# A change to a kernel

A Trainium2 kernel in Tile. Each change is traced through the code before it is run; then its result is given, and at the end why.

## The inputs

From the reference program:

~~~python
D_MODEL = 1024
BATCH = 1
SEQ = 2048
DEPTH = 2
DEC_BATCH = 1
DEC_SEQ = 64
PAST_LEN = 256
CHUNK = 64
HEAD_DIM = 64
N_HEADS_A = 16
N_KV_A = 2
WINDOW_A = 128
PAST_CHUNKS_A = WINDOW_A // CHUNK
N_HEADS_B = 16
PAST_CHUNKS_B = 8
REL_CLIP_B = 128
T5_BUCKETS = 32
T5_MAX_DIST = 128
WIDTH_A = N_HEADS_A * HEAD_DIM
WIDTH_B = N_HEADS_B * HEAD_DIM
IN_A = 2 * WIDTH_A + 2 * N_KV_A * HEAD_DIM
IN_B = 2 * WIDTH_B + 2 * N_HEADS_B * HEAD_DIM
EPS = 1e-6
NEG_INF = -1e30
kernel_name = 'hybrid_streaming_swa_sink_chunkband_step'
_drawn_inputs = setup_inputs
def setup_inputs(seed: int = 0) -> dict:
    key = jax.random.key(seed)
    ks = jax.random.split(key, 20)
    f32 = jnp.float32
    la = min(WINDOW_A, PAST_LEN)
    lb = min(PAST_CHUNKS_B * CHUNK, PAST_LEN)
    nrm = lambda k, shape, s=1.0: (jax.random.normal(k, shape, f32) * s).astype(f32)
    return {
        'x_prompt': nrm(ks[0], (BATCH, SEQ, D_MODEL)),
        'x_sample': nrm(ks[1], (DEC_BATCH, DEC_SEQ, D_MODEL)),
        'cache_k_a': nrm(ks[2], (DEC_BATCH, la, N_KV_A, HEAD_DIM)),
        'cache_v_a': nrm(ks[3], (DEC_BATCH, la, N_KV_A, HEAD_DIM)),
        'cache_k_b': nrm(ks[4], (DEC_BATCH, lb, N_HEADS_B, HEAD_DIM)),
        'cache_v_b': nrm(ks[5], (DEC_BATCH, lb, N_HEADS_B, HEAD_DIM)),
        't5_table': nrm(ks[6], (T5_BUCKETS, N_HEADS_A), 0.3),
        'norm_a': 1.0 + nrm(ks[7], (D_MODEL,), 0.02),
        'w_in_a': nrm(ks[8], (D_MODEL, IN_A), D_MODEL ** -0.5),
        'q_norm_a': 1.0 + nrm(ks[9], (HEAD_DIM,), 0.02),
        'k_norm_a': 1.0 + nrm(ks[10], (HEAD_DIM,), 0.02),
        'sinks_a': nrm(ks[11], (N_HEADS_A,), 0.5),
        'w_out_a': nrm(ks[12], (WIDTH_A, D_MODEL), WIDTH_A ** -0.5),
        'norm_b': 1.0 + nrm(ks[13], (D_MODEL,), 0.02),
        'w_in_b': nrm(ks[14], (D_MODEL, IN_B), D_MODEL ** -0.5),
        'q_norm_b': 1.0 + nrm(ks[15], (HEAD_DIM,), 0.02),
        'k_norm_b': 1.0 + nrm(ks[16], (HEAD_DIM,), 0.02),
        'rel_bias_b': nrm(ks[17], (N_HEADS_B, 2 * REL_CLIP_B + 1), 0.3),
        'w_out_b': nrm(ks[18], (WIDTH_B, D_MODEL), WIDTH_B ** -0.5),
    }
def setup_inputs(seed=0):
    import zlib
    import numpy as np
    out = dict(_drawn_inputs(seed))
    spreads = {}
    factors = {'t5_table': 2.804,
     'norm_a': 2.834,
     'q_norm_a': 8.0,
     'sinks_a': 64.0,
     'norm_b': 2.726,
     'q_norm_b': 8.0,
     'rel_bias_b': 4.377}
    for name, (base, spread) in spreads.items():
        noise = np.random.default_rng([zlib.crc32(name.encode()), seed]).standard_normal(out[name].shape)
        drawn = base * np.exp(spread * noise) if base else spread * noise
        out[name] = __import__('jax').numpy.asarray(drawn.astype(out[name].dtype))
    for name, factor in factors.items():
        out[name] = (out[name] * factor).astype(out[name].dtype)
    return out
~~~

## The kernel

This version passes the check below. Parts that the changes do not touch are left out, as marked.

~~~python
import math
from contextlib import ExitStack
import concourse.bass as bass
import concourse.tile as tile
from concourse import mybir
from concourse.masks import make_identity
from concourse._compat import with_exitstack
F32 = mybir.dt.float32
F32R = mybir.dt.float32r
AF = mybir.ActivationFunctionType
ALU = mybir.AluOpType
AX = mybir.AxisListType
P = 128
D = 1024
KC = 8
SEQ = 2048
TS = 64
TOK = SEQ + TS
UT = 256
NU = SEQ // UT
NT = SEQ // P
NO = 8
OT = TOK // NO
HD = 64
CA = 128
CB = 256
EPS = 1e-6
BIG = 1e30
VL = 383
WB = 3
XB = 3
XR = 5
XN = 7
EARLY = 3
MORE = 4.7
WN = 15
WP = 5
AVG_A = 5.02
AL, AP_ = 0.7, 4
BL, BP_ = 1.8, 4
FR = 0.6
KEEP = [1, 1] + [0] * (NU - 1)
PACE_B = 2.45
PACE_S = 2.9
QY = 1
QS = 0
NS = 4
DT = 256
ATTENTION = {
    "p", "ph", "pl", "q1", "G", "gt", "o1", "pa", "pb", "sq", "f", "nm", "sm", "VT", "VS",
}
AHEAD = 2
# ... lines 53 to 86 left out
):
    nc = tc.nc
    cp = ctx.enter_context(tc.tile_pool(name="cp", bufs=1))
    sb = ctx.enter_context(tc.tile_pool(name="sb", bufs=2))
    attention = ExitStack()
    at = attention.enter_context(tc.tile_pool(name="at", bufs=1, reuse_waits="tile"))
    pp = ctx.enter_context(tc.tile_pool(name="pp", bufs=2, space=bass.MemoryType.PSUM))
    dr = ctx.enter_context(tc.tile_pool(name="dr", bufs=1, space=bass.MemoryType.DRAM))
    uid = [0]
    def const(shape, name, dt=F32):
        return cp.tile(shape, dt, tag=name, name=name)
    def t(tag, shape, bufs=2, dt=F32):
        uid[0] += 1
        pool = at if tag in ATTENTION else sb
        return pool.tile(shape, dt, tag=tag, name=f"{tag}_{uid[0]}", bufs=bufs)
    def lasting(shape, name, dt=F32):
        return at.tile(shape, dt, tag=name, name=name, bufs=1)
    def psum(tag, cols, bufs, pool=None):
        uid[0] += 1
        return (pool or pp).tile([P, cols], F32, tag=tag, name=f"{tag}_{uid[0]}", bufs=bufs)
# ... lines 107 to 127 left out
    held = {}
    def constants():
        load(qkg, qk_gain)
        load(sink, sinks.partition_broadcast(P))
        load(tab[:32], t5_table)
        held["oh"] = oh = t("row", [P, VL], 2)
        load(oh[:32, :VL], t5_onehot)
        load(kgr, k_gain_row.partition_broadcast(P))
        nc.vector.tensor_scalar(qsc, qkg[:, 0:2], -1.0, 1.0, op0=ALU.mult, op1=ALU.mult)
        nc.vector.tensor_scalar(ksc, qkg[:, 2:4], HD ** 0.5, 1.0, op0=ALU.mult, op1=ALU.mult)
        nc.vector.tensor_scalar(nsink, sink, -1.0, 1.0, op0=ALU.mult, op1=ALU.mult)
        nc.vector.tensor_scalar(kgr, kgr, HD ** 0.5, 1.0, op0=ALU.mult, op1=ALU.mult)
    vec = dr.tile([2, 16, VL], F32, tag="vec", name="vec")
    skew = dr.tile([2, 16, P, VL], F32, tag="skew", name="skew")
    def behind(x, anchor):
        tc.add_manual_dep(
            x, anchor.name,
            mybir.DependencyInfo(mybir.DependencyClass.NoSync, mybir.DependencyReason.DATA),
            reason="order",
        )
    def bias_vectors_a():
        oh = held["oh"]
        ps = psum("tp", 512, 1)
        nc.tensor.matmul(ps[:16, :VL], tab[:32, :16], oh[:32, :VL], start=True, stop=True)
        held["va"] = va = t("row", [P, VL], 2)
        nc.vector.tensor_scalar(va[:16, :VL], ps[:16, :VL], -1.0, 1.0, op0=ALU.mult, op1=ALU.mult)
    def bias_vectors_b():
        held["vb"] = vb = t("res", [P, 2 * OT], 2)
        vr = t("res", [P, 2 * OT], 2)
        load(vr[:16, :257], rel_rev)
        nc.vector.memset(vb[:16, 0:127], 0.0)
        nc.vector.tensor_scalar(
            vb[:16, 127:383], vr[:16, 0:256], vr[:16, 0:1], -1.0, op0=ALU.subtract, op1=ALU.mult
        )
    def keep(layer):
        store(vec[layer], held[("va", "vb")[layer]][:16, :VL])
    def spread(layer, q):
        for h in range(4 * q, 4 * q + 4):
            row = t("row", [P, VL], 2)
            ld = load(row, vec[layer, h].partition_broadcast(P))
            st = store(skew[layer, h], row)
            if layer or q:
                behind(ld.ins, held["last"])
                behind(st.ins, held["last"])
    BT = lasting([P, 3 * 640], "BT")
# ... lines 173 to 202 left out
    def copy_caches(i):
        dst, src, n = (
            (ka_s, ck_a_rows[0], 64), (va_s, ck_a_rows[1], 64),
            (kb_s, ck_b_rows[0], 192), (vb_s, ck_b_rows[1], 192),
        )[i]
        behind(store(dst[0:n, :], src[64 : 64 + n, :]).ins, held["last"])
# ... lines 209 to 211 left out
    og = [dr.tile([P, KC, TOK], F32, tag=n, name=n) for n in ("oga", "ogb")]
    x1 = dr.tile([P, KC, TOK], F32, tag="x1", name="x1")
    xs = dr.tile([P, 2 * KC * TOK], F32, tag="xsa", name="xsa")
    xo = dr.tile([P, 4 * NU + 1, 8 * P], F32, tag="xo", name="xo")
    class Item:
        pass
    class Background:
        def __init__(self):
            self.queue, self.anchors, self.cost, self.lazy = [], {}, 0.0, False
        def put(self, cost, fn, urgent=False, lazy=False):
            it = Item()
            it.fn, it.cost, it.urgent = fn, cost, urgent
            if urgent:
                self.queue.insert(sum(q.urgent for q in self.queue), it)
            else:
                self.queue.append(it)
            self.cost += cost
            if not (self.lazy or lazy):
                self.run(it)
            return it
        def anchor(self, *instructions):
            for r in instructions:
                self.anchors[r.ins.engine] = r.ins
        def run(self, it):
            if it.fn is None:
                return
            fn, it.fn = it.fn, None
            self.queue.remove(it)
            self.cost -= it.cost
            traced = nc.cur_bb.bb.instructions
            start = len(traced)
            fn()
            for x in traced[start:]:
                a = self.anchors.get(x.engine)
                if a is not None and self.lazy:
                    tc.add_manual_dep(
                        x, a.name,
                        mybir.DependencyInfo(mybir.DependencyClass.NoSync, mybir.DependencyReason.DATA),
                        reason="background",
                    )
        def drain(self, budget):
            while self.queue and budget > 0:
                budget -= self.queue[0].cost
                self.run(self.queue[0])
        def share(self, least, parts):
            self.drain(max(least, self.cost / parts))
    bg = Background()
    def load_weights(g, *specs, small=-1):
        chunks, raws = [], []
        for src, C in specs:
            J = 512 // C
# ... lines 263 to 265 left out
        def fetch():
            c = len(raws)
            if c < len(chunks):
                src, C, J, _ = chunks[c]
                if spare and c % 2 and c > WB:
                    raw = t("p", [P, 640], 3)[:, :512]
                else:
                    raw = t("wraw", [P, 512], WB)
                rv = raw.rearrange("p (k c) -> p k c", k=J)
                held["w"] = load(rv, src).ins
                raws.append(rv)
        def split(i, w):
            def fn():
                _, C, J, k0 = chunks[i]
                rv = raws[i]
                if i == small:
                    w.h, w.l = ([t("ev", [P, 256], 4, F32R) for _ in range(2)] for _ in range(2))
                    for e in range(2):
                        split_to(w.h[e], w.l[e], rv[:, 0, 256 * e : 256 * e + 256])
                    fetch()
                    return
                w.h = wh = t("wh", [P, J, C], WN, F32R)
                w.l = wl = t("wl", [P, J, C], WN, F32R)
                if g is None:
                    nc.scalar.copy(wh, rv)
                    nc.vector.tensor_tensor(wl, rv, wh.bitcast(F32), op=ALU.subtract)
                else:
                    for j in range(J):
                        s = gain[:, g, k0 + j : k0 + j + 1]
                        r = nc.scalar.activation(wh[:, j, :], rv[:, j, :], AF.Identity, scale=s)
                        if C == 256:
                            held["wh"] = r.ins
                        nc.vector.scalar_tensor_tensor(
                            wl[:, j, :], rv[:, j, :], s, wh[:, j, :].bitcast(F32),
                            op0=ALU.mult, op1=ALU.subtract,
                        )
                fetch()
# ... lines 303 to 311 left out
        def emit(m=len(chunks)):
            while len(raws) < min(WB + spare, len(chunks)):
                fetch()
            for _ in range(min(m, len(todo))):
                i, w = todo.pop(0)
                w.item = bg.put(0.66, split(i, w), lazy=filler.n > 0)
        return ws, fetch, emit
    def weights_of(w, k):
        wt, j = w[k]
        bg.run(wt.item)
        return wt.h[:, j, :], wt.l[:, j, :]
    def weight_columns(w, k, c0, n):
        wt, j = w[k]
        bg.run(wt.item)
        if isinstance(wt.h, list):
            return tuple(a[c0 // 256][:, c0 % 256 : c0 % 256 + n] for a in (wt.h, wt.l))
        return tuple(a[:, j, c0 : c0 + n] for a in (wt.h, wt.l))
    def parts_of(xx, T, joint):
        if joint:
            return xx[:, : 4 * T].rearrange("p (k s) -> p k s", k=2), None
        v = xx[:, : 4 * T].rearrange("p (e k s) -> p e k s", e=2, k=2)
        return v[:, 0], v[:, 1]
    def load_act(src, o, T, squares=False, joint=False, lead=None, cache=None, cached=False):
# ... lines 335 to 337 left out
        def kept(c):
            return cache[:, o * 2 * KC + 4 * c * T : o * 2 * KC + 4 * (c + 1) * T]
        if cached:
            for c in range(4):
                xx = t("xx", [P, 4 * OT], XN, F32R)
                held["last"] = load(xx[:, : 4 * T].bitcast(F32), kept(c)).ins
                x.parts.append(parts_of(xx, T, joint))
            return x
        def fetch():
            c = len(raws)
            if c < 4:
                raw = t("xraw", [P, 2 * OT], XR)
                rv = raw[:, : 2 * T].rearrange("p (k s) -> p k s", k=2)
                held["last"] = load(rv, src[:, 2 * c : 2 * c + 2, o : o + T]).ins
                raws.append(rv)
        def split(c):
            def fn():
                if len(raws) <= c:
                    bg.run(x.squares[c - XB])
                rv = raws[c]
                xx = t("xx", [P, 4 * OT], XN, F32R)
                xh, xl = parts = parts_of(xx, T, joint)
                if joint:
                    nc.scalar.copy(xh[:, :, :T], rv)
                    nc.gpsimd.tensor_tensor(xh[:, :, T:], rv, xh[:, :, :T].bitcast(F32), op=ALU.subtract)
                else:
                    nc.scalar.copy(xh, rv)
                    nc.gpsimd.tensor_tensor(xl, rv, xh.bitcast(F32), op=ALU.subtract)
                x.parts.append(parts)
                if cache is not None:
                    store(kept(c), xx[:, : 4 * T].bitcast(F32))
                if not squares:
                    fetch()
            return fn
        def square(c):
            def fn():
                s2 = t("res", [P, 2 * OT], 2)[:, : 2 * T].rearrange("p (k s) -> p k s", k=2)
                sq = nc.scalar.activation(s2, raws[c], AF.Square)
                if lead is not None and c > 0:
                    behind(sq.ins, held["wh"])
                part = t("ev", [P, 256], 4)[:, : 2 * T if joint else T]
                nc.vector.tensor_tensor(part[:, :T], s2[:, 0], s2[:, 1], op=ALU.add)
                if x.sum:
                    nc.vector.tensor_tensor(x.sum[0][:, :T], x.sum[0][:, :T], part[:, :T], op=ALU.add)
                else:
                    x.sum.append(part)
                if joint and c == 3:
                    nc.vector.tensor_copy(x.sum[0][:, T:], x.sum[0][:, :T])
                fetch()
            return fn
        for _ in range(XB):
            fetch()
            if lead is not None:
                lead()
        for c in range(4):
            x.items.append(bg.put(0.52, split(c), lazy=lead is not None and c == 3))
            if squares:
                x.squares.append(bg.put(0.7, square(c), lazy=lead is not None and c > 0))
        return x
    rr = [const([P, NT + 1], f"rms{l}") for l in range(2)]
    kept = {}
    def sums_of(t0, n):
        u = t0 // UT
        if u not in kept:
            if u < 4:
                kept[u] = t("ev", [P, 256], 4)
            elif u < 6:
                kept[u] = t("row", [P, VL], 2)
            else:
                kept[u] = BT[:, 512 + UT * (u - 6) :]
        return kept[u][:, t0 % UT : t0 % UT + n]
    def add_squares(half, m, o, rv):
        s2 = [t("pa", [P, 384], 4)[:, :OT] for _ in range(2)]
        for k in range(2):
            nc.scalar.activation(s2[k], rv[:, k], AF.Square)
        def fn():
            if half or m == 3:
                nc.vector.tensor_tensor(s2[0], s2[0], s2[1], op=ALU.add)
            cut = (o // UT + 1) * UT
            for t0, t1 in ((o, cut), (cut, o + OT)):
                a, b = (s2[k][:, t0 - o : t1 - o] for k in range(2))
                acc = sums_of(t0, t1 - t0)
                if half or m == 3:
                    b = acc
                nc.vector.tensor_tensor(acc, a, b, op=ALU.add)
                if half == 1 and m == 3 and t0 == SEQ:
                    nc.vector.tensor_copy(sums_of(TOK, TS), sums_of(SEQ, TS))
        return fn
    def scales_of(t0, t1):
        ps = psum("o", 512, 1)
        w = t1 - t0
        for i in range(w):
            tok = (t0 + i) * P
            nc.tensor.matmul(ps[:, 2 * i : 2 * i + 2], sums_of(tok, P), ones, start=True, stop=True)
        v = t("f", [P, 16], 3)[:, :w]
        nc.vector.tensor_scalar(
            v, ps[:, : 2 * w].rearrange("p (i e) -> p i e", e=2)[:, :, 0], 1.0 / D, EPS, op0=ALU.mult, op1=ALU.add
        )
        nc.gpsimd.tensor_tensor(rr[1][:, t0:t1], v, mhalf[:, :w], op=ALU.pow)
    def token_scales(layer, unit, x, ps):
# ... lines 438 to 441 left out
        _, T, tiles = unit
        for i, (tt, t0, n) in enumerate(tiles):
            nc.tensor.matmul(ps[:, 2 * i : 2 * i + 2], part[:, i * P : (i + 1) * P], ones, start=True, stop=True)
        v = t("ms", [P, 4])
        w = len(tiles)
# ... lines 447 to 457 left out
        _, T, tiles = unit
# ... lines 459 to 477 left out
    def project_b(e, n, xc, w, res):
        ps = psum("pj", 512, 2)
        for k in range(KC):
            wh, wl = weights_of(w, k)
            if n < P:
                xk = xc.joint[:, k]
                if k == 0:
                    nc.tensor.matmul(ps, xk, wh, start=True, stop=False)
                nc.tensor.matmul(ps[:n], xk[:, :n], wl, start=False, stop=False)
                if k > 0:
# ... lines 488 to 499 left out
    SLOT = {n: i for i, n in enumerate(("A11", "A12", "A21", "A22"))}
    def operand(xx):
        v = xx[:, : 8 * P].rearrange("p (e k s) -> p e k s", e=2, k=4)
        return v[:, 0], v[:, 1]
    def load_b(unit, hp):
        u, T, tiles = unit
        x = Item()
        x.op, x.items = {}, []
        def cached(n, i):
            xx = t("xx", [P, 4 * OT], XN, F32R)
            held["last"] = load(xx[:, : 8 * P].bitcast(F32), xo[:, i]).ins
            return xx
        def split(xx, xh, xl, rv, i):
            nc.scalar.copy(xh, rv)
            nc.gpsimd.tensor_tensor(xl, rv, xh.bitcast(F32), op=ALU.subtract)
            store(xo[:, i], xx[:, : 8 * P].bitcast(F32))
        if T == TS:
# ... lines 517 to 519 left out
            raw = t("xraw", [P, 2 * OT], XR)[:, :512].rearrange("p (k s) -> p k s", k=8)
            held["last"] = load(raw, x1[:, :, SEQ:TOK]).ins
            def fn():
                xx = t("xx", [P, 4 * OT], XN, F32R)
                x.joint = v = xx[:, : 8 * P].rearrange("p (k s) -> p k s", k=8)
                split(xx, v[:, :, :TS], v[:, :, TS:], raw, 4 * NU)
            x.items.append(bg.put(0.52, fn))
            return x
        names = ("A11", "A12", "A21", "A22")
        raw = {}
        def raws():
            for e in range(2):
                for i in range(2):
                    r = t("xraw", [P, 2 * OT], XR)[:, :512].rearrange("p (k s) -> p k s", k=4)
                    held["last"] = load(r, x1[:, 4 * i : 4 * i + 4, u * UT + e * P : u * UT + e * P + P]).ins
                    raw["A%d%d" % (e + 1, i + 1)] = r
        def part(n, src):
            def fn():
                xx = t("xx", [P, 4 * OT], XN, F32R)
                xh, xl = operand(xx)
                split(xx, xh, xl, raw[src], 4 * u + SLOT[n])
                x.op[n] = xh, xl
            return fn
        if hp == 0:
            raws()
            x.items = [bg.put(0.52, part(n, n)) for n in names]
        else:
            for n in names:
                x.op[n] = operand(cached(n, 4 * u + SLOT[n]))
        return x
    def project(tile_, xc, w, C, res, ps=None):
        tt, t0, n = tile_
        ps = ps or psum("pj", 512, 2)
        for k in range(KC):
            wh, wl = weights_of(w, k)
            xh, xl = xc.parts[k // 2]
            if xl is None:
                if k == 0:
                    nc.tensor.matmul(ps[:, :C], xh[:, k % 2, :], wh, start=True, stop=False)
                nc.tensor.matmul(ps[:n, :C], xh[:, k % 2, :n], wl, start=False, stop=False)
                if k > 0:
# ... lines 561 to 592 left out
    def head_norm(n, src, whole=False):
        H = src.shape[1] // HD
        f = []
        def squares_whole():
            sq = t("sq", [P, 256], 2)
            f.append(t("f", [P, 16], 3)[:, :4])
            fv = f[0][:n, :H]
            nc.scalar.activation(sq[:n, : H * HD], src, AF.Square)
            nc.vector.tensor_reduce(fv, sq[:n, : H * HD].rearrange("p (h d) -> p h d", d=HD), axis=AX.X, op=ALU.add)
            nc.vector.tensor_scalar(fv, fv, HD * EPS, 1.0, op0=ALU.add, op1=ALU.mult)
            nc.gpsimd.tensor_tensor(fv, fv, mhalf[:n, :H], op=ALU.pow)
        def squares():
            sq = t("sq", [P, 256], 2)
            f.append(t("f", [P, 16], 3)[:, :4])
            fv = f[0][:n, :H]
            for h in range(H):
                c = slice(h * HD, (h + 1) * HD)
                nc.vector.tensor_tensor_reduce(
                    out=sq[:n, c], in0=src[:, c], in1=src[:, c], op0=ALU.mult, op1=ALU.add,
                    scale=1.0, scalar=HD * EPS, accum_out=fv[:, h : h + 1],
                )
            nc.gpsimd.tensor_tensor(fv, fv, mhalf[:n, :H], op=ALU.pow)
        def scale():
            fv = f[0][:n, :H]
            sv = src.rearrange("p (h d) -> p h d", d=HD)
            nc.vector.tensor_tensor(sv, sv, fv.unsqueeze(2).to_broadcast([n, H, HD]), op=ALU.mult)
        return [bg.put(0.15 * H, squares_whole if whole else squares, True), bg.put(0.1 * H, scale, True)]
    def gate(n, g):
        def fn():
            W = g.shape[1]
            e = t("sq", [P, 256], 2)
            nc.scalar.activation(e[:n, :W], g, AF.Tanh, scale=0.5)
            nc.vector.scalar_tensor_tensor(g, e[:n, :W], 1.0, g, op0=ALU.add, op1=ALU.mult)
        return [bg.put(0.3, fn)]
    def split_v(n, src, vt):
        sv = src.rearrange("p (h d) -> p h d", d=HD)
        nc.scalar.copy(vt[:n, :, 0:HD], sv)
        nc.gpsimd.tensor_tensor(vt[:n, :, HD:P], sv, vt[:n, :, 0:HD].bitcast(F32), op=ALU.subtract)
    def store_kv(layer, n, kn, v, kdst, vdst):
        def fn():
            ko = t("sq", [P, 256], 2)[:, : 2 * HD]
            nc.gpsimd.tensor_tensor(ko[:n], kn, kgr[:n, layer, :], op=ALU.mult)
            store(kdst, ko[:n])
            store(vdst, v)
        return bg.put(0.1, fn)
    KA = lasting([P, SEQ], "KA", F32R)
    KB = lasting([P, SEQ], "KB", F32R)
    VT = t("VT", [P, NT, 2, P], 1, F32R)
    KSA = lasting([P, CB + TS], "KSA", F32R)
    KSB = lasting([P, CB + TS], "KSB", F32R)
    VS = t("VS", [P, 3, 2, P], 1, F32R)
    def value_tiles():
        if "VB" not in held:
            held["VB"] = t("VT", [P, NT, 2 * HD], 1), t("VS", [P, 3, 2 * HD], 1)
        return held["VB"]
    def split_to(dst_hi, dst_lo, src, scale=None):
        if scale is None:
            a = nc.scalar.copy(dst_hi, src)
            b = nc.vector.tensor_tensor(dst_lo, src, dst_hi.bitcast(F32), op=ALU.subtract)
        else:
            a = nc.scalar.activation(dst_hi, src, AF.Identity, scale=scale)
            b = nc.vector.scalar_tensor_tensor(
                dst_lo, src, scale, dst_hi.bitcast(F32), op0=ALU.mult, op1=ALU.subtract
            )
        return a, b
# ... lines 658 to 676 left out
    def transpose(out, in_):
        n = in_.shape[0]
        nc.tensor.transpose(out, in_, ident[:n, :n])
# ... lines 680 to 682 left out
    def zero(x):
        nc.gpsimd.memset(x.bitcast(F32), 0.0)
    for q in Q2:
        zero(q[64:128])
    def low_queries():
        turn[0] += 1
        return Q2[turn[0] % 2]
    class Filler:
        def __init__(self):
            self.jobs, self.n, self.gen, self.done, self.total = [], -1, None, 0.0, 0.0
            self.attending = False
        def add(self, prefetch, weights, gen, early=True):
            j = Item()
            j.prefetch, j.weights, j.gen, j.early = prefetch, weights, gen, early
            self.jobs.append(j)
        def step(self):
# ... lines 699 to 722 left out
            if not self.attending:
                bg.drain(FR * c)
            return True
        def to(self, mark):
            while self.done < mark - 0.01 and self.step():
                pass
    filler = Filler()
    finished = {}
    def layer_a():
# ... lines 732 to 734 left out
        def add_unit(qd, place, unit):
# ... lines 736 to 742 left out
            def prefetch():
                lead = None
                if qd == 0 and u == 0:
                    (st.wkv, st.w[0]), lead, st.emit[0] = load_weights(0, (w_kv_a, 256), (w_qg_a[0], 512))
                cache = None if qd < KEEP[u] else xs
                sums = qd == 0 and u < 2
                if qd == 0 and u > 1:
                    row_scales(unit)
                st.x[qd, u] = x = load_act(x0, u * UT, T, sums, T == TS, lead, cache, qd > KEEP[u])
                if qd == 0 and u == 0:
                    constants()
                return x
            def weights(*m):
                if qd not in st.emit:
                    (st.w[qd],), _, st.emit[qd] = load_weights(0, (w_qg_a[qd], 512))
                st.emit[qd](*m)
                if qd == 0:
                    for q in st.x[0, 0].squares:
                        bg.run(q)
            def take_kv(it, ps):
                tt, t0, n = it.tile
                last = u == NU
                it.kv = pr = evacuate(0, tt, n, ps, 256, 0)
                kn, v = pr[:n, 0:128], pr[:n, 128:256]
                split_v(n, v, VS[:, 1] if last else VT[:, tt])
                it.knorm = head_norm(n, kn)
                if last:
                    it.knorm.append(store_kv(0, n, kn, v, ka_s[64:128, :], va_s[64:128, :]))
                elif tt == NT - 1:
                    it.knorm.append(store_kv(0, n, kn, v, ka_p, va_p))
            def take_qg(it, ps):
                tt, t0, n = it.tile
                it.pr, it.gate = evacuate(0, tt, n, ps, 512, 256)
                it.todo += head_norm(n, it.pr[:n, 0:256]) + gate(n, it.gate[:n])
                it.ready = True
            def both(gens):
                left, c = list(gens), [0.0] * len(gens)
                while left:
                    for g in list(left):
                        try:
                            yield next(g)
                        except StopIteration as e:
                            c[left.index(g)] = e.value
                            left.remove(g)
                return c
# ... lines 788 to 882 left out
        def queries(it, tp):
            n = it.tile[2]
            it.q1 = q1 = t("q1", [P, 4, P], 2, F32R)
            it.q2 = q2 = low_queries().rearrange("p (h s) -> p h s", h=4)
            d1 = [q1.rearrange("p (j e) s -> p j e s", e=2)[:, :, hh, :n] for hh in range(2)]
            d2 = [q2.rearrange("p (j e) s -> p j e s", e=2)[0:64, :, hh, :n] for hh in range(2)]
            src = [tp[r].rearrange("p (j s) -> p j s", j=2) for r in halves]
            for hh, rows in enumerate(halves):
                nc.scalar.activation(d1[hh][rows], src[hh], AF.Identity, scale=qsc[rows, 0:1])
            it.todo = []
            it.low = d1, d2, src
        def lows(it):
            d1, d2, src = it.low
            for hh, rows in enumerate(halves):
                nc.vector.scalar_tensor_tensor(
                    d2[hh], src[hh], qsc[rows, 0:1], d1[hh][rows].bitcast(F32),
                    op0=ALU.mult, op1=ALU.subtract,
                )
            for hh, rows in enumerate(halves):
                nc.vector.tensor_copy(d1[hh][halves[1 - hh]], d1[hh][rows].bitcast(F32))
        def scores(it):
# ... lines 904 to 914 left out
            K = (KA, KB)[kv]
            if u == NU:
                K = (KSA, KSB)[kv]
# ... lines 918 to 927 left out
            for h in range(4):
                if h % 2 == 0:
                    S = psum_a("sa", 512, 4)
                    Sv += [S[:, 0:256], S[:, 256:512]]
                nc.tensor.matmul(Sv[h][:n, :nk], it.q1[:, h, :n], keys_, start=True, stop=False)
                nc.tensor.matmul(Sv[h][:n, :nk], it.q2[:, h, :n], keys_, start=False, stop=True)
            it.nm = nm = t("nm", [P, 4], 3)
            it.sm = sm = t("sm", [P, 4], 3)
# ... lines 936 to 961 left out
        def values(it):
# ... lines 963 to 967 left out
            for c, (vt, kn) in enumerate(it.vts):
                PT = psum_a("sa", 512, 4)
# ... lines 970 to 975 left out
        def outputs(it):
# ... lines 977 to 979 left out
            O = psum("o", 512, 1)
# ... lines 981 to 992 left out
        def pipeline():
            N = len(items)
# ... lines 995 to 1018 left out
    def gate_t(GT, n):
        J = GT.shape[1]
        gt = t("gt", [P, 256], 1)
        gtv = gt[:, : J * n].rearrange("p (j s) -> p j s", j=J)
        nc.scalar.activation(gtv, GT, AF.Identity, scale=0.5)
        return gtv
    def finish_pairs(Ov, gtv, n, dst):
        J = gtv.shape[1]
        o1 = t("o1", [P, 256])
        o1v = o1[:, : J * n].rearrange("p (j s) -> p j s", j=J)
        for hh, rows in enumerate(halves):
            nc.scalar.copy(o1v[rows], Ov[64:128, :, hh, :])
        for hh, rows in enumerate(halves):
            nc.vector.tensor_tensor(o1v[rows], Ov[0:64, :, hh, :], o1v[rows], op=ALU.add)
        nc.gpsimd.tensor_tensor(o1v, gtv, o1v, op=ALU.mult)
        store(dst, o1v)
    def layer_b():
# ... lines 1036 to 1038 left out
        def add_unit(hp, unit):
# ... lines 1040 to 1042 left out
            its.append(it)
            last = u == NU
            cols = slice(2 * hp * HD, (2 * hp + 2) * HD)
            def prefetch():
                for j in range(NO):
                    assert finished["x1", j] == 2 or j * OT >= u * UT + T
                st.x[hp, u] = x = load_b(unit, hp)
                return x
            def weights(*m):
                if hp not in st.emit:
                    (st.w[hp],), _, st.emit[hp] = load_weights(1, (w_in_b[hp], 512))
                st.emit[hp](*m)
            def take_qk(e, pr):
                n = tiles[e][2]
                it.prs[e] = pr
                it.todo += head_norm(n, pr[:n, 0:256], True)
            def take_vg(e, v, g):
                tt, _, n = tiles[e]
                vb, vs = value_tiles()
                nc.gpsimd.tensor_copy(vs[:n, 2] if last else vb[:n, tt], v[:n])
                it.gate[e] = g
                it.todo += gate(n, g[:n])
            def keep_kv(e, v):
                tt, _, n = tiles[e]
                kn = it.prs[e][:n, 128:256]
                if last:
                    it.todo.append(store_kv(1, n, kn, v[:n], kb_s[192:256, cols], vb_s[192:256, cols]))
                elif tt >= NT - 4:
                    o = (tt - (NT - 4)) * P
                    it.todo.append(store_kv(1, n, kn, v[:n], kb_p[o : o + P, cols], vb_p[o : o + P, cols]))
# ... lines 1073 to 1095 left out
        def queries(it):
# ... lines 1097 to 1100 left out
            if u == 1:
                load_cache(ckt_b[it.hp], cv_b[it.hp], CB, True)
            tp = psum("tp", 512, 1)
            for e, (tt, t0, n) in enumerate(tiles):
# ... lines 1105 to 1118 left out
            def low(hh, rows):
                def fn():
                    nc.vector.scalar_tensor_tensor(
                        q2[rows, hh, :T], qt[hh], qsc[rows, 1:2], q1[rows, hh, :T].bitcast(F32),
                        op0=ALU.mult, op1=ALU.subtract,
                    )
                    nc.vector.scalar_tensor_tensor(
                        kd[hh][halves[1 - hh]], kt[hh], gk[rows], kd[hh][rows].bitcast(F32),
                        op0=ALU.mult, op1=ALU.subtract,
                    )
                    nc.vector.tensor_copy(q1[halves[1 - hh], hh, :T], q1[rows, hh, :T].bitcast(F32))
                return fn
            it.todo = [bg.put(1.0, low(hh, rows), True) for hh, rows in enumerate(halves)]
        def scores(it, i, h):
            u, T, tiles = it.unit
# ... lines 1134 to 1136 left out
            bias = st.bias[hp][h]
            last = u == NU
            tt, t0, n = tiles[i]
            if i == 0 and h == 0:
# ... lines 1141 to 1144 left out
                it.p, it.pt = {}, {}
                it.base = 0 if last else max(tt - 4, 0)
            if last:
                K, k0, nk = (KSA, KSB)[h], 0, CB + TS
                near, b0 = P, 256
# ... lines 1150 to 1153 left out
            S = psum_b("sb", 1024, 2)
            rows = halves[h]
            o = 512 - near
            for c0, c1 in ((0, near), (near, nk)):
# ... lines 1158 to 1160 left out
                dst = S[:n, o + c0 : o + c1]
                nc.tensor.matmul(dst, it.q1[:, h, t0 : t0 + n], kk, start=True, stop=False)
                nc.tensor.matmul(dst, it.q2[:, h, t0 : t0 + n], kk, start=False, stop=True)
            nmh = it.nm[:n, 2 * i + h : 2 * i + h + 1]
            it.p[i, h] = p = t("p", [P, 640], 3)
            if last:
                nc.gpsimd.memset(p[:n, nk : 3 * P], 0.0)
                nc.gpsimd.memset(p[n:, : 3 * P], 0.0)
# ... lines 1169 to 1177 left out
            if i == len(tiles) - 1 and h == 1:
                w = 2 * len(tiles)
                nc.vector.reciprocal(it.sm[:n, :w], it.sm[:n, :w])
                it.G = G = t("G", [P, 256])
                if last:
                    nc.gpsimd.memset(G[n:, :P], 0.0)
                for e in range(len(tiles)):
# ... lines 1185 to 1190 left out
        def values(it, i, h):
            u, T, tiles = it.unit
            last = u == NU
            tt, t0, n = tiles[i]
            if i == 0:
                it.pt[h] = t(("ph", "pl")[h], [P, 6, 256], 2)
            if last:
                sizes, kb = [P, P, P], 0
            else:
                kt0 = max(tt - 4, 0)
                sizes, kb = [P] * (tt - kt0 + 1), kt0 - it.base
            PT = psum_b("sb", 1024, 2)
# ... lines 1203 to 1209 left out
        def gates(it):
            u, T, tiles = it.unit
            it.O = psum("o", 512, 1)
            GT = it.O[:, UT:]
            for e, (_, t0, _) in enumerate(tiles):
                transpose(GT[:, t0 : t0 + P], it.G[:, e * P : (e + 1) * P])
            it.gt = gate_t(GT[:, :T].rearrange("p (j s) -> p j s", j=1), T)
        def outputs(it):
            u, T, tiles = it.unit
            last = u == NU
            sizes = it.sizes
            O, gt = it.O, it.gt
            vb, vs = value_tiles()
            if last:
                mm = [(vs[:, c], c, 0, TS) for c in range(len(sizes))]
            else:
# ... lines 1226 to 1244 left out
        def pipeline():
            filler.attending = False
            bg.lazy = True
            zero(value_tiles()[1][TS:, 2])
            for q in Q2:
# ... lines 1250 to 1252 left out
            filler.to(its[1].mark)
            filler.attending = True
            prev = pend = None
            for x, it in enumerate(its):
                heads = [(i, h) for h in range(2) for i in range(len(it.unit[2]))]
                c0 = filler.done
                end, near = c0 + (PACE_B if len(heads) == 4 else PACE_S) * len(heads), 1e9
                if x + 2 < len(its):
                    near = its[x + 2].mark
# ... lines 1262 to 1264 left out
                def goal(s):
                    filler.to(c0 + min((end - c0) * s / (2 * len(heads)), (near - c0) * s / NS))
                for y, (i, h) in enumerate(heads):
# ... lines 1268 to 1283 left out
                    if y == (QY if len(heads) == 4 else QS) and x + 1 < len(its):
                        queries(its[x + 1])
                        near = 1e9
                assert x + 2 >= len(its) or its[x + 2].ready
            values(*prev)
# ... lines 1289 to 1294 left out
        return pipeline
    def output_jobs(layer, half, xin, xout, W, count, early=True, small=-1):
        st = Item()
        st.x, st.emit = {}, None
        def weights(*m):
            if st.emit is None:
                (st.w,), _, st.emit = load_weights(None, ((w_o_a, w_o_b)[layer][half], 512), small=small)
            st.emit(*m)
        def add_unit(j):
            o = j * W
            def prefetch():
                for u, T, tiles in units:
                    if u * UT < o + W and u * UT + T > o:
                        assert finished[layer, u] == (4 * len(tiles), 8)[layer]
                st.x[j] = x = load_act(og[layer], o, W)
                return x
# ... lines 1311 to 1346 left out
    def sample_output(st, xx):
# ... lines 1348 to 1353 left out
        nc.gpsimd.tensor_tensor(x[:, :, TS:], raw, x[:, :, :TS].bitcast(F32), op=ALU.subtract)
        def work(half):
            ps = psum("pj", 512, 2)
            rt = psum(("tp", "o")[half], 512, 1)
            for k in (0, 7, 1, 2, 3, 4, 5, 6):
                wide = 256 if isinstance(st[half].w[k][0].h, list) else 512
                for c in range(0, 512, wide):
                    wh, wl = weight_columns(st[half].w, k, c, wide)
                    out = ps[:, c : c + wide]
                    if k == 0:
                        nc.tensor.matmul(out, x[:, k], wh, start=True, stop=False)
                    nc.tensor.matmul(out[:TS], x[:, k, :TS], wl, start=False, stop=False, skip_group_check=wide < 512)
                    if k > 0:
                        nc.tensor.matmul(out, x[:, k], wh, start=False, stop=k == 6, skip_group_check=wide < 512)
            for m in range(4):
                transpose(rt[:TS, m * P : (m + 1) * P], res[:, 4 * half + m])
            a = t("res", [P, 2 * OT], 2)[:, :512]
            nc.scalar.copy(a, ps)
            nc.vector.tensor_tensor(a[:TS], ps[:TS], a[TS:], op=ALU.add)
            nc.vector.tensor_tensor(a[:TS], rt[:TS], a[:TS], op=ALU.add)
            store(y_s[:, 512 * half : 512 * half + 512], a[:TS])
        return work
    def block_output(ow, pw, st):
        LAST = (SEQ - 2 * DT) // (2 * DT)
        s = Item()
        s.A, s.R, s.x, s.T, s.q = {}, {}, {}, {}, {}
        def ot(tag, shape, bufs, dt=F32):
            uid[0] += 1
            return ow.tile(shape, dt, tag=tag, name=f"{tag}_{uid[0]}", bufs=bufs)
        def banks(name):
            if name == "b":
                return [psum("pj", 512, 2) for _ in range(2)]
            if name == "d":
                return [psum("tp", 512, 1), psum("o", 512, 1)]
            return [psum("pw", 512, 4, pw) for _ in range(2)]
        def weight_raw(k):
            q = {}
            for pair in (((1, 1), (0, 1)), ((0, 0), (1, 0))):
                r = ot("R", [P, 1024], 6)
                for e, (i, n) in enumerate(pair):
                    q[i, n] = v = r[:, 512 * e : 512 * e + 512]
                    kk = 4 * i + k
                    load(v, w_o_b[n, kk // 2, :, kk % 2, :])
            s.q[k] = q
        def weight_sums(k):
            q = s.q[k]
            t3, t2, t1, t4 = q[0, 1], q[0, 0], q[1, 1], q[1, 0]
            op = nc.vector.tensor_tensor
            op(t3, q[1, 1], t3, op=ALU.subtract)
            op(t2, t2, t3, op=ALU.add)
            if k % 2 == 0:
                s.t4 = ot("p1", [P, 1024], 2)
            keep4 = s.t4[:, 512 * (k % 2) : 512 * (k % 2) + 512]
            op(keep4, t4, t2, op=ALU.subtract)
            op(t1, t1, t2, op=ALU.subtract)
            for n, v in (("t2", t2), ("t3", t3), ("t1", t1)):
                w = ot("tw", [P, 2, 512], 12, F32R)
                nc.scalar.copy(w[:, 0], v)
                e = nc.vector if n == "t2" else nc.gpsimd
                e.tensor_tensor(w[:, 1], v, w[:, 0].bitcast(F32), op=ALU.subtract)
                s.T[n, k] = w[:, 0], w[:, 1]
            s.last = keep4
        def weight_last(k, v):
            def fn():
                w = t("wh", [P, 1, 512], WN, F32R)[:, 0], t("wl", [P, 1, 512], WN, F32R)[:, 0]
                nc.scalar.copy(w[0], v)
                nc.gpsimd.tensor_tensor(w[1], v, w[0].bitcast(F32), op=ALU.subtract)
                s.T["t4", k] = w
            return fn
        def columns(n, k, m):
            if n[0] == "t":
                return tuple(a[:, m * P : m * P + P] for a in s.T[n, k])
            i, j = int(n[1]), int(n[2])
            return weight_columns(st[j].w, 4 * i + k, m * P, P)
        def pair(x):
            return x.rearrange("p (k s) -> p k s", k=2)
        def raw(b, i, j):
            if b >= LAST:
                return
            o = 2 * DT * (b + 1) + i * DT
            out = []
            for c in range(2):
                if (i, j) == (0, 1) or (i, j, c) == (1, 1, 1):
                    r = ot("oq", [P, 512], 3)
                else:
                    r = t("xraw", [P, 2 * OT], XR)[:, :512]
                k = 4 * j + 2 * c
                load(pair(r), og[1][:, k : k + 2, o : o + DT])
                out.append(r)
            s.A[b, i, j] = out
        def residual(b, i, j):
            if b >= LAST:
                return
            o = 2 * DT * (b + 1) + i * DT
            s.R[b, i, j] = r = ot("R", [P, 1024], 6)
            load(r.rearrange("p (k s) -> p k s", k=4), x1[:, 4 * j : 4 * j + 4, o : o + DT])
        def operand(g):
# ... lines 1451 to 1453 left out
            A = lambda i, j: s.A[b, i, j]
            op = nc.vector.tensor_tensor
            if n == 2:
                s.A[b, "s1"] = [ot("os", [P, 512], 4) for _ in range(2)]
                s.A[b, "s2"] = [ot("os", [P, 512], 4) for _ in range(2)]
            out = []
            for c in range(2):
                if n == 2:
                    s1, s2 = s.A[b, "s1"][c], s.A[b, "s2"][c]
                    op(s1, A(1, 0)[c], A(1, 1)[c], op=ALU.add)
                    op(s2, s1, A(0, 0)[c], op=ALU.subtract)
                    op(A(0, 1)[c], A(0, 1)[c], s2, op=ALU.subtract)
                elif n == 4:
                    op(A(1, 0)[c], A(0, 0)[c], A(1, 0)[c], op=ALU.subtract)
                key = ((b, 0, 0), (b, 0, 1), (b, 0, 1), (b, "s2"), (b, 1, 0), (b, "s1"), (b, 1, 1))[n]
                a = s.A[key][c]
                xx = t("xx", [P, 4 * OT], XN, F32R)
                hi, lo = xx[:, :512], xx[:, 512:1024]
                nc.scalar.copy(hi, a)
                e = nc.vector if c else nc.gpsimd
                e.tensor_tensor(lo, a, hi.bitcast(F32), op=ALU.subtract)
                out.append((pair(hi), pair(lo)))
            s.x[g] = out
        def product(b, n):
            g = 7 * b + n
            if n == 3:
                raw(b + 1, 0, 0)
                raw(b + 1, 0, 1)
                residual(b + 1, 0, 0)
            elif n == 4:
                raw(b + 1, 1, 0)
                raw(b + 1, 1, 1)
                residual(b + 1, 0, 1)
            elif n == 6:
                residual(b + 1, 1, 1)
                residual(b + 1, 1, 0)
            operand(g + AHEAD)
            x = s.x.pop(g)
            name = "aacbbdb"[n]
            first = n in (0, 2, 3, 5)
            if first:
                s.bank[name] = banks(name)
            acc = s.bank[name]
            w = ("w00", "w10", "w11", "t2", "t3", "t1", "t4")[n]
            dsts = (
                (), ((0, 0),), ((0, 1),), ((0, 1),), ((1, 1),), ((1, 1), (0, 1)), ((1, 0),)
            )[n]
            R = lambda i, j: s.R[b, i, j]
            def add(e, i, j, srcs):
                r = R(i, j)
                e.tensor_tensor(r[:, 512 * h : 512 * h + 512], srcs, r[:, 512 * h : 512 * h + 512], op=ALU.add)
            if n == 0:
                s.p1 = ot("p1", [P, 1024], 2)
            for h in range(2):
                for e in range(2):
                    m = 2 * h + e
                    dst = acc[h][:, DT * e : DT * e + DT]
                    for k in range(4):
                        xh, xl = (a[:, k % 2] for a in x[k // 2])
                        wh, wl = columns(w, k, m)
                        nc.tensor.matmul(dst, wh, xh, start=first and e == 0 and k == 0, stop=False, skip_group_check=True)
                        nc.tensor.matmul(dst, wh, xl, start=False, stop=False, skip_group_check=True)
                        nc.tensor.matmul(dst, wl, xh, start=False, stop=k == 3, skip_group_check=True)
                if n == 0:
                    nc.scalar.copy(s.p1[:, 512 * h : 512 * h + 512], acc[h])
                else:
                    for i, j in dsts:
                        add(nc.vector, i, j, acc[h])
            if 1 <= n <= 3:
                for h in range(2):
                    add(nc.gpsimd, *((1, 1), (0, 1), (1, 0))[n - 1], s.p1[:, 512 * h : 512 * h + 512])
            for i, j in dsts if n in (1, 5, 6) else ():
                o = 2 * DT * (b + 1) + i * DT
                store(y[:, 4 * j : 4 * j + 4, o : o + DT], R(i, j).rearrange("p (k s) -> p k s", k=4))
        s.bank = {}
        def run(sample):
            left = filler.total - filler.done
            for k in range(3):
                weight_raw(k)
            work = sample(ot("sx", [P, 1024], 1, F32R))
            for k in range(4):
                if k == 1:
                    weight_raw(3)
                weight_sums(k)
                bg.put(0.7, weight_last(k, s.last), lazy=True)
                if k == 1:
                    filler.to(filler.done + left / 2)
                    for i, j in ((0, 0), (0, 1), (1, 0), (1, 1)):
                        raw(0, i, j)
                    operand(0)
                    operand(1)
            for i, j in ((0, 1), (1, 1), (1, 0), (0, 0)):
                residual(0, i, j)
            filler.to(filler.total)
            work(1)
            work(0)
            bg.drain(1e9)
            for b in range(LAST):
                for n in range(7):
                    product(b, n)
        return run
    with tc.manual_schedule(engines={mybir.EngineType.PE}):
        attend_a = layer_a()
        for half in range(2):
            output_jobs(0, half, x0, x1, OT, NO)
        attend_b = layer_b()
        st = {1: output_jobs(1, 1, x1, y, DT, 2)}
        st[0] = output_jobs(1, 0, x1, y, DT, 2, False, 7)
        with tc.tile_pool(name="pa", bufs=4, space=bass.MemoryType.PSUM) as scores_pool[0]:
            attend_a()
        with tc.tile_pool(name="pb", bufs=2, space=bass.MemoryType.PSUM) as scores_pool[0]:
            attend_b()
        filler.attending = False
        attention.close()
        with tc.tile_pool(name="ow", bufs=1, reuse_waits="tile") as ow, tc.tile_pool(
            name="pw", bufs=4, space=bass.MemoryType.PSUM, reuse_waits="tile"
        ) as pw:
            block_output(ow, pw, st)(lambda xx: sample_output(st, xx))
_OUTS = [
    (P, KC, SEQ),
    (TS, D),
    (P, 2 * HD),
    (P, 2 * HD),
    (512, D),
    (512, D),
    (P, 2 * HD),
    (P, 2 * HD),
    (CB, D),
    (CB, D),
]
def _t5_onehot():
    import numpy as np
    rel = np.arange(VL) - 255
    n = np.abs(rel)
    lim = [12, 16, 23, 32, 46, 64, 91]
    large = 8 + np.sum(n[:, None] >= np.array(lim)[None, :], axis=1)
    b = np.where(rel > 0, 16, 0) + np.where(n < 8, n, large)
    oh = np.zeros((32, VL), np.float32)
    oh[b, np.arange(VL)] = 1.0
    return oh
def kernel(**inputs):
    import numpy as np
    import concourse.bacc as _bacc
    import concourse.tile as _tile
    from concourse import mybir as _mybir
    from concourse.bass_utils import run_bass_kernel_spmd as _run
    a = {k: np.asarray(v) for k, v in inputs.items()}
    def kblocks(w):
        n = w.shape[1]
        return w.reshape(4, 2, P, n).transpose(0, 2, 1, 3)
# ... lines 1604 to 1658 left out
    for name, arr in ins.items():
        arr = np.ascontiguousarray(arr)
        arrays[f"in_{name}_dram"] = arr
        args.append(
            nc.dram_tensor(f"in_{name}_dram", arr.shape, _mybir.dt.from_np(arr.dtype), kind="ExternalInput").ap()
        )
    for i, shape in enumerate(_OUTS):
        args.append(nc.dram_tensor(f"out_{i}_dram", shape, _mybir.dt.float32, kind="ExternalOutput").ap())
    with _tile.TileContext(nc, schedule_with_timeline_sim=True) as tc:
        hybrid_encoder_kernel(tc, *args)
    r = _run(nc, [arrays], core_ids=[0])
# ... lines 1670 to 1675 left out
~~~

## The check

Each version is built for the chip and then run in the instruction-level simulator with its race detector on. The run must end, and the outputs must be finite and agree with the reference within bounds. A version can fail by a data race, a semaphore race, a deadlock, NaN or inf, wrong values, a read of memory that it has not written, or a refusal by the build. The simulator fills memory that was never written with NaN and refuses most reads of bytes that still belong to an earlier tile. Tile gives a tile its slot at its first write; tiles of one tag take their slots in the order in which the code first writes them, while other ready work may be reordered; a deadlock over slots is found when the kernel is built.

## Change 1, to the kernel above

~~~diff
--- before.py
+++ after.py
@@ -1402,7 +1402,7 @@
             op(t3, q[1, 1], t3, op=ALU.subtract)
             op(t2, t2, t3, op=ALU.add)
             if k % 2 == 0:
-                s.t4 = ot("p1", [P, 1024], 2)
+                s.t4 = ot("p1", [P, 1024], 3)
             keep4 = s.t4[:, 512 * (k % 2) : 512 * (k % 2) + 512]
             op(keep4, t4, t2, op=ALU.subtract)
             op(t1, t1, t2, op=ALU.subtract)
@@ -1503,7 +1503,7 @@
                 r = R(i, j)
                 e.tensor_tensor(r[:, 512 * h : 512 * h + 512], srcs, r[:, 512 * h : 512 * h + 512], op=ALU.add)
             if n == 0:
-                s.p1 = ot("p1", [P, 1024], 2)
+                s.p1 = ot("p1", [P, 1024], 3)
             for h in range(2):
                 for e in range(2):
                     m = 2 * h + e
@@ -1528,6 +1528,7 @@
         s.bank = {}
         def run(sample):
             left = filler.total - filler.done
+            later = []
             for k in range(3):
                 weight_raw(k)
             work = sample(ot("sx", [P, 1024], 1, F32R))
@@ -1535,7 +1536,7 @@
                 if k == 1:
                     weight_raw(3)
                 weight_sums(k)
-                bg.put(0.7, weight_last(k, s.last), lazy=True)
+                later.append(weight_last(k, s.last))
                 if k == 1:
                     filler.to(filler.done + left / 2)
                     for i, j in ((0, 0), (0, 1), (1, 0), (1, 1)):
@@ -1545,11 +1546,13 @@
             for i, j in ((0, 1), (1, 1), (1, 0), (0, 0)):
                 residual(0, i, j)
             filler.to(filler.total)
-            work(1)
-            work(0)
-            bg.drain(1e9)
             for b in range(LAST):
                 for n in range(7):
+                    if (b, n) == (0, 2):
+                        work(1)
+                        work(0)
+                        for fn in later:
+                            fn()
                     product(b, n)
         return run
     with tc.manual_schedule(engines={mybir.EngineType.PE}):
~~~

### Trace

1. Hunks in order:
- `weight_sums`: tag `p1` in pool `ow` goes from 2 to 3 slots of [P, 1024] F32, 4096 B each.
- `product`, n == 0: the same tag, same new count.
- `run`: new Python list `later`.
- `run`: the `weight_last` closures go into `later` instead of the background queue.
- `run`: `work(1)`, `work(0)` and `bg.drain(1e9)` leave their place. At (b, n) == (0, 2), both works and then the four closures are called, before `product(0, 2)`. Tags touched: `wh`, `wl`, `res`, PSUM `pj`, `tp`, `o`.

2. `p1` ring. `weight_sums` allocates at k = 0 and k = 2 (call them t4a, t4b). `product` allocates at n == 0 for b = 0, 1, 2, since LAST = (2048 - 512) // 512 = 3. That makes five tiles. With two slots, the third tile, needed by `nc.scalar.copy(s.p1[...], acc[h])` in product 0, would wait for t4a's readers. Those readers now come after `work`, which PE runs after product 1, which itself waits for that copy: a cycle. With three slots the third tile gets a fresh slot. The fourth, at b = 1, reuses t4a's after closures 0 and 1, all emitted at (0, 2). The third slot breaks the cycle.

3. Do the closures still hold the right data? `weight_last(k, s.last)` takes `v` by value at the call, so each keeps its own half of t4a or t4b. Nothing writes those halves again before the closures read them. `s.T["t4", k]` is set at (0, 2) and first read by `columns("t4", ...)` at n == 6. The name exists in time.

4. `wh`/`wl` slots, WN = 15. Half 1 holds eight chunks of J = 1, C = 512. Half 0 holds seven, because `small=7` puts chunk 7 into four `ev` tiles. 8 + 7 = 15, so the four closures need freed slots. Products use w00, w10 and w11: half 0 chunks 0..7 and half 1 chunks 4..7. Half 1 chunks 0..3 have `work(1)` as last reader, so four slots free there. The closures follow `work(1)` in the code, and nothing PE must do before `work(1)` (products 0 and 1) reads t4. These closures remain the last four tiles of the tag, as before. No slot cycle.

5. PE order is manual: product 0, product 1, work(1), work(0), product 2. Product 0 reads `s.x[0]`, product 1 `s.x[1]`, both produced by `operand(0)` and `operand(1)` earlier. Product 0 writes two `pw` banks ("a"); product 1 adds into the same banks after the ACT copy. `work` takes `pj` twice and `tp` and `o` once each: four banks of `pp`, disjoint from `pw`. Product 3 takes the `pj` pair and product 5 takes `tp` and `o`, both after `work`; Tile orders the evacuations `nc.scalar.copy(a, ps)` and the two adds before reuse. The Trainium skill's PSUM page says engines must be kept apart by bank; separate live tiles do that here. Accumulation is intact.

6. `xx`, XN = 7. Operands 0, 1, 2 hold six tiles; `operand(3)` in product 1 takes a seventh and an eighth. The eighth waits only for product 0's matmuls. `work` uses `sx`, a tile of its own with one slot, never allocated again. Neither blocks PE before `work`.

7. Could the sample's residual, read by `transpose(rt..., res[:, 4 * half + m])`, sit in a rotating tag and now live too long? Its allocation is in left-out lines of `sample_output`. Suppose it is `xraw`: the five `xraw` tiles of `raw(0, ...)` are A00 two, A10 two, A11 one, so at worst a later one waits for `work`. A00 comes first, and A01 is in `oq`; products 0 and 1 need only those. `operand(2)` needs A10 and A11, but only product 2 consumes it, after `work`. Its ACT copy, emitted ahead of the `p1` copy, would be unready, yet ACT is not manually scheduled and the `p1` copy is ready work of another tag. So even that case leaves a legal order.

8. `R`, six slots. Eight weight tiles and then four residuals. `weight_last` reads `p1`, not `R`, so deferring it holds no `R` slot. The adds of products 1 and 2 reach the residuals as before.

9. Removed drain: does any queued item go unrun? Weight splits run on demand through `bg.run(wt.item)`, in `weights_of` and `weight_columns`. `filler.to(filler.total)` remains before products and drains some work per step. `low` items are needed by attention already finished. The `store_kv` items are appended to `it.knorm` in layer A and to `it.todo` in layer B; the lines consuming these lists are left out, so their run is not printed. The printed purpose of this final drain is the `weight_last` items, which are now called directly.

10. Space. `ow` after: R 24576, p1 12288, tw 49152, oq 6144, os 8192, sx 4096: 104448 B, up 4096. Printed `at` tiles: KA and KB 16384, VT 16384, VS 3072, KSA and KSB 2560, BT 7680, p 7680, ph and pl 24576, pa 6144, q1 4096, G 2048, gt 1024, o1 2048, sq 2048: 95744 B, before `Q2`, `pb`, `f`, `nm`, `sm`. `at` closes before `ow` opens. Two `Q2` tiles of 512 columns would be 4096 B if kept there, and `pb` adds several KiB more, so `at`'s peak is plausibly as large as the new `ow`. The total cannot be formed, as `Q2`, `pb` and parts of `sb` and `cp` are unseen. This stays the main uncertainty.

11. Operand legality: no instruction is new, only moved; ACT, GpSimd and DVE operands are unchanged. GpSimd in the closures reads SBUF only. The outputs `y_s` and `y` are different DRAM tensors, so moving the sample's store past products changes no order that matters.

12. Weighing: the riskiest access is the later read of t4a and t4b by the closures, closed by `ot("p1", [P, 1024], 3)` together with calling them after `work(1)`. The arithmetic is the same. What remains is possible lack of 4 KiB and an unseen leftover in the background queue. The forecast is a pass.

Verdict before the run: it passes the check (chance of passing: 80 in 100).

### Result

The version passed the check.

## Why change 1 passed

A near version deadlocked:

~~~text
DeadlockException: Deadlock detected!
Tile wh_5296_25705 (needed by I-25707, InstTensorCopy from kernel.py::1419) is waiting for a slot of tag 'wh' of pool 'sb' (bufs=15); all of that tag's slots are held by wh_5033_24405, wh_5039_24429, wh_5042_24435, wh_5045_24441, wh_5050_24461, wh_5116_24745, wh_5120_24763, wh_5122_24767, wh_5210_25257, wh_5218_25303, wh_5221_25309, wh_5224_25315, wh_5231_25344, wh_5234_25350, wh_5236_25354.
Tile p1_5339_25906 (needed by I-25931, InstTensorCopy from kernel.py::1518) is waiting for a slot of tag 'p1' of pool 'ow' (bufs=2); all of that tag's slots are held by p1_5285_25668, p1_5313_25792.
[cut]
~~~

From that version to this one:

~~~diff
--- before.py
+++ after.py
@@ -1403,5 +1403,5 @@
             op(t2, t2, t3, op=ALU.add)
             if k % 2 == 0:
-                s.t4 = ot("p1", [P, 1024], 2)
+                s.t4 = ot("p1", [P, 1024], 3)
             keep4 = s.t4[:, 512 * (k % 2) : 512 * (k % 2) + 512]
             op(keep4, t4, t2, op=ALU.subtract)
@@ -1504,5 +1504,5 @@
                 e.tensor_tensor(r[:, 512 * h : 512 * h + 512], srcs, r[:, 512 * h : 512 * h + 512], op=ALU.add)
             if n == 0:
-                s.p1 = ot("p1", [P, 1024], 2)
+                s.p1 = ot("p1", [P, 1024], 3)
             for h in range(2):
                 for e in range(2):
@@ -1529,4 +1529,5 @@
         def run(sample):
             left = filler.total - filler.done
+            later = []
             for k in range(3):
                 weight_raw(k)
@@ -1536,5 +1537,5 @@
                     weight_raw(3)
                 weight_sums(k)
-                bg.put(0.7, weight_last(k, s.last), lazy=True)
+                later.append(weight_last(k, s.last))
                 if k == 1:
                     filler.to(filler.done + left / 2)
@@ -1551,5 +1552,6 @@
                         work(1)
                         work(0)
-                        bg.drain(1e9)
+                        for fn in later:
+                            fn()
                     product(b, n)
         return run
~~~

The easiest break is a slot cycle around `p1`. PE is under `manual_schedule`, so products 0 and 1 precede `work(1)`. Product 0's `nc.scalar.copy(s.p1[...], acc[h])` needs a third `p1` tile, after the two that hold the t4 sums. Those two are released only by `weight_last`, whose `wh` tiles need slots. All 15 are taken (8 chunks of half 1, 7 of half 0), and half 1 chunks 0..3 are last read by `work(1)`.

`ot("p1", [P, 1024], 3)` breaks the circle: product 0 writes a fresh slot, PE reaches `work(1)`, four `wh` slots free, and the closures run. The tile at b = 1 can then take the first t4 slot.

The near version had 2 slots. Its message shows both waits: the `weight_last` copy wants `wh_5296_25705` with 15 holders, and product 0's copy wants `p1_5339_25906` while `p1_5285_25668` and `p1_5313_25792` hold the tag. The number 5296 lies between 5285 and 5313, so a background drain likely traced the first closure early. The `later` list puts all four after `work(0)`, where their slots can come free. By the code, `later` with 2 slots would still close the circle; 3 slots with `bg.put` is not run. The message names the holders but not when they release; that a slot frees only after its tile's accessors is how Tile releases a tile.

On a chip. No chip run of this version is shown, and a pass in the simulator leaves that open.

The trace in hindsight. The forecast was right, by the right cause. Step 2 decided it: five `p1` tiles, the third needed before `work`; the near version's message shows the two slot waits of that cycle, and the PE order that joins them is read from the code. Step 4 supplied the other half: 8 + 7 = 15 `wh` slots, as many as the message's holders. The sums of step 10 recount to 104448 B and 95744 B. Step 7 supposed a tag for a left-out allocation; steps 9 and 10 left doubts on left-out lines. The result settles that the space suffices and that no lost background item spoils a checked output; it does not show which tag step 7's tile uses.

To carry over. When work that frees one tag's slots moves behind other manually ordered PE work, list which tiles that earlier work must first write and whether their slots are held by readers waiting on the moved work. Count the ring for the tiles alive together, and emit the waiting readers after the work that frees their own slots.
